# A change to a kernel

A Trainium2 kernel in raw Bass for eight cores. Each change is traced through the code before it is run; then its result is given, and at the end why.

## The inputs

From the reference program:

~~~python
D_MODEL = 1024
BATCH = 4
SEQ = 4096
DEPTH = 2
DEC_BATCH = 128
DEC_SEQ = 8
PAST_LEN = 8192
PAGE_SIZE = 128
N_HEADS = 16
N_KV_HEADS = 2
HEAD_DIM = 64
GROUP = N_HEADS // N_KV_HEADS
ATTN_WIDTH = N_HEADS * HEAD_DIM
KV_WIDTH = N_KV_HEADS * HEAD_DIM
CONV_DIM = D_MODEL
CONV_GROUPS = 16
CONV_WIDTH = 3
WINDOW = 128
BLOCK = 128
N_BUCKETS = 32
MAX_DISTANCE = 128
D_FF = 4 * D_MODEL
N_BRANCH = 2
N_MOD = 6
RMS_EPS = 1e-6
NEG_INF = -1e30
PROJ_COLS = 3 * CONV_DIM + ATTN_WIDTH + 2 * KV_WIDTH + N_BRANCH * D_MODEL
SPLITS = (CONV_DIM, 2 * CONV_DIM, 3 * CONV_DIM, 3 * CONV_DIM + ATTN_WIDTH,
          3 * CONV_DIM + ATTN_WIDTH + KV_WIDTH, 3 * CONV_DIM + ATTN_WIDTH + 2 * KV_WIDTH)
kernel_name = "hybrid_conv_swa_sink_decoder_step"
def setup_inputs(seed: int = 0) -> dict:
    key = jax.random.key(seed)
    ks = jax.random.split(key, 26)
    def nrm(k, shape, scale):
        return jax.random.normal(k, shape, jnp.float32) * scale
    buf = min(WINDOW, PAST_LEN)
    return {
        "x_prompt": nrm(ks[0], (BATCH, SEQ, D_MODEL), 1.0),
        "x_sample": nrm(ks[1], (DEC_BATCH, DEC_SEQ, D_MODEL), 1.0),
        "c_prompt": nrm(ks[2], (BATCH, D_MODEL), 1.0),
        "c_sample": nrm(ks[3], (DEC_BATCH, D_MODEL), 1.0),
        "state_conv": nrm(ks[4], (DEPTH, DEC_BATCH, CONV_WIDTH - 1, CONV_DIM), 1.0),
        "cache_k": nrm(ks[5], (DEPTH, DEC_BATCH, buf, N_KV_HEADS, HEAD_DIM), 1.0),
        "cache_v": nrm(ks[6], (DEPTH, DEC_BATCH, buf, N_KV_HEADS, HEAD_DIM), 1.0),
        "w_ada": nrm(ks[7], (DEPTH, D_MODEL, N_MOD * D_MODEL), 0.3 * D_MODEL ** -0.5),
        "b_ada": nrm(ks[8], (DEPTH, N_MOD * D_MODEL), 0.02),
        "g_pre1": 1.0 + nrm(ks[9], (DEPTH, D_MODEL), 0.05),
        "w_in": nrm(ks[10], (DEPTH, D_MODEL, PROJ_COLS), D_MODEL ** -0.5),
        "conv_w": nrm(ks[11], (DEPTH, CONV_WIDTH, CONV_DIM), CONV_WIDTH ** -0.5),
        "w_br_conv": nrm(ks[12], (DEPTH, CONV_DIM, D_MODEL), CONV_DIM ** -0.5),
        "w_br_attn": nrm(ks[13], (DEPTH, ATTN_WIDTH, D_MODEL), ATTN_WIDTH ** -0.5),
        "w_o": nrm(ks[14], (DEPTH, D_MODEL, D_MODEL), D_MODEL ** -0.5),
        "sinks": nrm(ks[15], (DEPTH, N_HEADS), 0.5),
        "g_post1": 1.0 + nrm(ks[16], (DEPTH, D_MODEL), 0.05),
        "g_pre2": 1.0 + nrm(ks[17], (DEPTH, D_MODEL), 0.05),
        "w_ff1": nrm(ks[18], (DEPTH, D_MODEL, D_FF), D_MODEL ** -0.5),
        "w_ff2": nrm(ks[19], (DEPTH, D_FF, D_MODEL), D_FF ** -0.5),
        "g_post2": 1.0 + nrm(ks[20], (DEPTH, D_MODEL), 0.05),
        "rel_table": nrm(ks[21], (N_BUCKETS, N_HEADS), 0.5),
    }
~~~

## The kernel

This version passes the check below. Parts that the changes do not touch are left out, as marked.

~~~python
import math
from contextlib import ExitStack
import numpy as np
import concourse.bass as bass
import concourse.mybir as mybir
from concourse.bass_utils import run_bass_kernel_spmd
F32 = mybir.dt.float32
BF16 = mybir.dt.bfloat16
AF = mybir.ActivationFunctionType
ALU = mybir.AluOpType
NCORES = 8
D = 1024
NCH = 8
DEPTH = 2
NPB = 18
NSEQ = 16
# ... lines 17 to 64 left out
    def done(self, ins, *keys):
        ins.then_inc(self.sem, self.step)
        self.n += self.step
        for key in keys:
            assert key not in self.at, (self.name, key)
            self.at[key] = self.n
class Engine:
# ... lines 72 to 74 left out
    def wait_ge(self, sig, *key):
        if sig.counted is None:
            return
        v = sig.counted[key]
        if v > self.passed.get(sig.name, 0):
            self.passed[sig.name] = v
            self.e.wait_ge(sig.sem, v)
T = 384
NTILE = 6
NWSLOT = 11
PER_PASS = 69
W_CG, W_KV, W_Q, W_GATE, W_BG, W_BRC, W_BRA, W_WO, W_FF1, W_FF2 = 0, 8, 9, 13, 21, 25, 29, 33, 37, 53
# ... lines 87 to 93 left out
        self.t, self.group, self.side = t, t // 2, t % 2
        self.has_s = t == NTILE - 1
        self.Tp = 256 if self.has_s else 384
        self.slot = 1 + 3 * self.side
    def lo(self, l):
        return 128 if self.t == 0 and l == 1 else 0
# ... lines 100 to 103 left out
TL = [Tile(t) for t in range(NTILE)]
def slice_of(kind, m):
    if kind in ("cg", "xc"):
        return W_CG + m, 0 if kind == "cg" else 1
    if kind in ("k", "v"):
        return W_KV, 0 if kind == "k" else 1
    first = {"q": W_Q, "gate": W_GATE, "bg": W_BG, "brc": W_BRC, "bra": W_BRA, "wo": W_WO, "ff1": W_FF1}[kind]
    return first + m // 2, m % 2
def following(t, l):
    if l + 1 < DEPTH:
        return t, l + 1
    return (t + 2, 0) if t + 2 < NTILE else None
def norm_chain(t, l, which, at):
# ... lines 117 to 119 left out
    for c in range(NCH):
        out.append((at["res"][c], ("res", which, t, l, c)))
        if nxt and c > 1:
            out.append((at["res"][c], ("sq", pre) + nxt + (c - 2,)))
    if nxt:
        out += [(at["res"][7], ("sq", pre) + nxt + (6,)), (at["res"][7], ("sq", pre) + nxt + (7,))]
        out.append((at["pre"], ("rms", pre) + nxt))
        for c in range(NCH):
            out.append((at["nrm"][c], ("nrm", pre) + nxt + (c,)))
# ... lines 129 to 133 left out
def woven(units, extras):
    out, extras = [], list(extras)
    for end, steps in units:
        out += steps
        while extras and extras[0][0] <= end:
            out.append(extras.pop(0)[1])
    return out + [s for _, s in extras]
def dense_block(t, l, kinds, first=0):
    return [(first + i, [("dense", t, l, kind, m)]) for i, (kind, m) in enumerate(kinds)]
def head_block(t, l, kinds, first=0):
    four = tuple(kinds[:4])
    return [(first + 1, [("four", t, l, four, 0)]), (first + 3, [("four", t, l, four, 1)])] + dense_block(t, l, kinds[4:], first + 4)
def pair(t, l, kind, m):
    return [("four", t, l, ((kind, m), (kind, m + 1)), part) for part in range(2)]
def ff2_block(t, l, ms, first=0):
    out = []
    for i, m in enumerate(ms):
# ... lines 151 to 161 stand in the diff
        return [("sc",) + u + (kb,), ("ex",) + u + (kb,), ("pr",) + u + (kb,)]
    events = [score(units[0], 0), score(units[0], 1)]
    for i, u in enumerate(units):
        more = i + 1 < len(units)
        events.append(score(units[i + 1], 0) if more else [])
# ... lines 167 to 173 stand in the diff
        out.append(s)
        out += late
        late = []
        done += w
        while i < len(events) and done * len(events) >= (i + 0.5) * total:
            out += events[i][:-1]
# ... lines 180 to 182 left out
def make_plan():
    plan = [("sq", "pre1", 0, 0, c) for c in range(NCH)] + [("rms", "pre1", 0, 0)]
    plan += [("mod", 0, "sc1"), ("mod", 0, "sh1")]
# ... lines 186 to 188 left out
    cgxc = [(kind, m) for m in range(NCH) for kind in ("cg", "xc")]
    ff1 = [("ff1", m) for m in range(32)]
    for group in range(NTILE // 2):
        for l in range(DEPTH):
            a, b = 2 * group, 2 * group + 1
            def mods(n):
                return [("mod",) + MODS[l, n]] if group == 0 and (l, n) in MODS else []
            last = (group - 1, 1) if l == 0 else (group, 0)
            for t in (a, b):
                p = head_block(t, l, [("q", m) for m in range(6)])
# ... lines 199 to 205 stand in the diff
                if t == a:
                    extras = first_b if last[0] < 0 else norm_chain(2 * last[0] + 1, last[1], "post2", AT_GATE)
# ... lines 208 to 216 stand in the diff
                p += dense_block(t, l, [("bra", m) for m in range(NCH)], 4)
                wo = [(13, pair(t, l, "wo", 0))]
                for m in range(2, NCH):
                    wo.append((12 + m, [("dense", t, l, "wo", m)] + ([("stat", "post1", t, l, m - 2)])))
                wo[-1][1].append(("stat", "post1", t, l, 6))
                plan += woven(p + wo, norm_chain(a, l, "post1", AT_WO) if t == b else [])
            plan += mods(4)
            for t in (a, b):
                plan += woven(head_block(t, l, ff1[:20]), norm_chain(b, l, "post1", AT_FF1) if t == a else [])
            plan += mods(5)
            for t in (a, b):
                plan += woven(dense_block(t, l, ff1[20:]) + ff2_block(t, l, range(2), 12), [])
            plan += mods(6)
            for t in (a, b):
                plan += woven(ff2_block(t, l, range(2, 4)), [])
            plan += mods(7)
            for t in (a, b):
                plan += woven(ff2_block(t, l, range(4, 8)), norm_chain(a, l, "post2", AT_FF2) if t == b else [])
            plan += mods(8)
    b = NTILE - 1
    end = {"rms": 0, "res": (0,) * 8}
    return plan + [s for _, s in norm_chain(b, DEPTH - 1, "post2", end)]
PLAN = make_plan()
def weight_order():
    out, seen = [], set()
    def use(key):
        if key not in seen:
            seen.add(key)
            out.append(key)
    for s in PLAN:
        if s[0] == "mod":
            for i in range(4):
                use(("mod", s[1], s[2], i))
        elif s[0] == "dense":
            use(("pass", TL[s[1]].group, s[2], slice_of(s[3], s[4])[0]))
        elif s[0] == "four":
            for kind, m in s[3]:
                use(("pass", TL[s[1]].group, s[2], slice_of(kind, m)[0]))
# ... lines 255 to 260 stand in the diff
    def din(name, shape):
        return nc.dram_tensor(name, list(shape), F32, kind="ExternalInput").ap()
    def dout(name, shape):
        return nc.dram_tensor(name, list(shape), F32, kind="ExternalOutput").ap()
    xin = din("xin", [NTILE, 128, NCH, T])
    xh_d = din("xh", [128, NCH, 128])
# ... lines 267 to 280 left out
    yout = dout("yout", [NTILE, 128, NCH, T])
# ... lines 282 to 288 left out
    def sb(name, shape, dt):
        return es.enter_context(nc.sbuf_tensor(name, list(shape), dt))
    signals = {}
    def signal(name, step=1):
        s = Signal(es.enter_context(nc.semaphore(name)), name, step, None if counts is None else counts[name])
        signals[name] = s
        return s
    xT = [sb("xT%d" % s, [128, NCH, T], F32) for s in range(2)]
    hu = [sb("hu%d" % s, [128, NCH * T + NCH * (T + 2)], BF16) for s in range(2)]
    big = [sb("big%d" % s, [128, 32, T], BF16) for s in range(2)]
    sqr2 = sb("sqr2", [128, 4, T], BF16)
    sqr = [sqr2[:, 2 * s:2 * s + 2, :] for s in range(2)]
    tmpc = sqr2[:].rearrange("p a t -> p (a t)").bitcast(F32).rearrange("p (u t) -> p u t", u=2)
    rstd = [sb("rstd%d" % s, [128, T], F32) for s in range(2)]
    hb = [h[:, 0:NCH * T].rearrange("p (c t) -> p c t", c=NCH) for h in hu]
    u_p = [h[:, NCH * T:NCH * T + NCH * (T + 2)].rearrange("p (c t) -> p c t", c=NCH) for h in hu]
    mixed = [h[:, 0:2 * NCH * T].bitcast(F32).rearrange("p (c t) -> p c t", c=NCH) for h in hu]
    att = sb("att", [128, 5120], F32)
# ... lines 307 to 309 left out
    xpre = [att[:, 0:NCH * T].rearrange("p (c t) -> p c t", c=NCH),
            big[0][:, 8:24, :].rearrange("p c t -> p (c t)").bitcast(F32).rearrange("p (c t) -> p c t", c=NCH)]
    tmpn = att[:, 3072:4608].rearrange("p (u t) -> p u t", u=4)
    kvout = [None, att[:, 4608:4864], att[:, 4864:5120]]
    bdmf = att[:, 0:128]
    identf = att[:, 128:256]
# ... lines 316 to 321 left out
    bflat = big[1].rearrange("p c t -> p (c t)")
    xh = bflat[:, 3072:5120].bitcast(F32).rearrange("p (c t) -> p c t", c=NCH)
    hh = bflat[:, 5120:6144].rearrange("p (c t) -> p c t", c=NCH)
    sqh = bflat[:, 6144:7168].rearrange("p (c t) -> p c t", c=NCH)
    rstdh = bflat[:, 7168:7424].bitcast(F32)
    cgh = bflat[:, 7424:7456].bitcast(F32).rearrange("p (c t) -> p c t", c=NCH)
    tmph = bflat[:, 7680:9728].bitcast(F32).rearrange("p (c t) -> p c t", c=NCH)
# ... lines 329 to 335 stand in the diff
    pack = sb("pack", [128, 361], F32)
    vecsT, cinT, es_t, hmask = pack[:, 0:208], pack[:, 208:344], pack[:, 344:360], pack[:, 360:361]
    u_s = sb("u_s", [128, NCH, NSEQ, 10], BF16)
    ustl = sb("ustl", [128, NCH, 32], F32)
    utail = sb("utail", [128, NCH, 2], F32)
    ucarry = sb("ucarry", [128, DEPTH, NCH, 2], BF16)
# ... lines 342 to 348 stand in the diff
    pall = es.enter_context(nc.psum_tensor("pall", [128, 4096], F32))
    BANK_D, BANK_O = 6, 7
    def bank(i):
        return pall[:, i * 512:(i + 1) * 512]
    ps_full = signal("ps_full")
# ... lines 354 to 359 stand in the diff
    xh_here, pack_here, setup_here = signal("xh_here", 16), signal("pack_here", 16), signal("setup_here", 16)
    ck_here, cv_here, sc_here = signal("ck_here", 16), signal("cv_here", 16), signal("sc_here", 16)
    y_out = [[signal("y_out%d%d" % (s, h), 16) for h in range(4)] for s in range(2)]
    kv_out, cache_out, convp_out, convs_out = signal("kv_out", 16), signal("cache_out", 16), signal("convp_out", 16), signal("convs_out", 16)
    def wsource(key):
        if key[0] == "mod":
            return w_ada[key[1], PARTS[key[2]][1] // 2 + key[3]]
        _, _, l, i = key
        if i < W_BRC:
            return w_in[l, i]
        if i < W_BRA:
            return w_brc[l, i - W_BRC]
        if i < W_WO:
            return w_bra[l, i - W_BRA]
        if i < W_FF1:
            return w_o[l, i - W_WO]
        if i < W_FF2:
            return w_ff1[l, i - W_FF1]
        return w_ff2[l, i - W_FF2]
    def wview(k, kch):
        return wslot[:, k % NWSLOT, :].rearrange("p (c e) -> p c e", c=kch)
    def row(gofs, l):
        return l * 104 + gofs
    def lo_of(which, t, l):
        return 0 if which == "pre1" else TL[t].lo(l)
    def x_of(which, t, l):
        return xpre[TL[t].side] if which == "pre1" and l == 0 and t >= 2 else xT[TL[t].side]
    def wait_x(eng, which, t, l, c):
        if which == "pre1" and l == 0:
            if t >= 2:
                eng.wait_ge(xpre_here[TL[t].side][c // 4], t)
            else:
                eng.wait_ge(x_here[TL[t].side][c // 4], t)
# ... lines 393 to 396 left out
    def square_of(which, t, m):
        s = TL[t].side
        if which == "post1":
            return big[s][:, 16 + m, :]
        if which == "pre2":
            return big[s][:, 24 + m, :]
        if which == "pre1":
            return big[s][:, m, :]
        return sqr[s][:, m % 2, :]
    AFFINE = {"pre1": (0, 1), "pre2": (3, 4)}
    GAIN = {"wo": (2, "ga1", "post1"), "ff2": (5, "ga2", "post2")}
# ... lines 408 to 413 stand in the diff
    last_unit = {key: [u for u in att_units if (u[0] // 2, u[1]) == key][-1] for key in first_unit}
    def tensor_program(pe):
        emptied = {}
        ring = {"dense": 0}
        held = {"attention": False}
        def next_bank():
            ring["dense"] += 1
            return 2 + ring["dense"] % 4 if held["attention"] else ring["dense"] % 6
        def claim(b):
            if b in emptied:
                pe.wait_ge(emptied[b][0], *emptied[b][1])
        def mm(out, lhsT, rhs, start, stop, **kw):
            return pe.e.matmul(out, lhsT=lhsT, rhs=rhs, start=start, stop=stop, **kw)
        def slice_here(k):
            pe.wait_ge(w_here[k % NWSLOT], k)
        def h_ready(which, t, l, c):
            pe.wait_ge(v_norm, "hb", which, t, l, c)
        def operand(kind, t, l, c, lo):
            s = TL[t].side
            if kind == "brc":
                pe.wait_ge(v_evac, "conv", t, l, c)
                return big[s][:, 16 + c, lo:T]
            if kind == "bra":
                pe.wait_ge(v_att, "fo", t, l, len(TL[t].units(l)) - 1)
                return big[s][:, 24 + c, lo:T]
            if kind == "wo":
                pe.wait_ge(v_evac, "merge", t, l, c)
                return big[s][:, c, lo:T]
            h_ready("pre2" if kind == "ff1" else "pre1", t, l, c)
            return hb[s][:, c, lo:T]
        def freed(kind, t, l, m):
            if kind == "xc":
                return (v_u, ("u", t, l, m))
            if kind in ("brc", "bra"):
                return (v_evac, (kind, t, l, m))
            if kind in ("wo", "ff2") and TL[t].has_s:
                return (v_evac, (kind, t, l, m))
# ... lines 451 to 453 left out
        def dense(t, l, kind, m):
# ... lines 455 to 467 left out
        def four(t, l, tiles, part):
            g = TL[t]
            if part == 0:
                held["four"] = [next_bank() for _ in tiles]
# ... lines 472 to 474 left out
                for (kind, m), b in zip(tiles, held["four"]):
# ... lines 476 to 484 left out
        def ff2(t, l, m, half):
# ... lines 486 to 529 left out
        def halo_norm():
            claim(BANK_O)
            for c in range(NCH):
                pe.wait_ge(a_sq, "h")
                ins = mm(bank(BANK_O)[:, 0:128], ones_m[:], sqh[:, c, :], c == 0, c == NCH - 1)
            ps_full.done(ins, ("h_stats",))
            emptied[BANK_O] = (a_norm, ("h_ln",))
        def halo_u():
            b = next_bank()
            claim(b)
            pe.wait_ge(a_norm, "hh")
            for part in range(2):
                for m in range(NCH):
                    k = WINDEX["pass", 0, 0, W_CG + m]
                    slice_here(k)
                    for c in range(NCH):
                        o = (part * NCH + m) * 2
                        ins = mm(bank(b)[:, o:o + 2], wview(k, 8)[:, c, part * 128:(part + 1) * 128], hh[:, c, 126:128], c == 0, c == NCH - 1)
            ps_full.done(ins, ("h_u",))
            bank_of["h_u"] = b
            emptied[b] = (v_u, ("h_u",))
        def halo_kv():
            b = next_bank()
            claim(b)
            k = WINDEX["pass", 0, 0, W_KV]
            wv = wview(k, 8)
            for c in range(NCH):
                mm(bank(b)[:, 0:128], wv[:, c, 0:128], hh[:, c, :], c == 0, c == NCH - 1)
            for c in range(NCH):
                ins = mm(bank(b)[:, 128:256], hh[:, c, :], wv[:, c, 128:256], c == 0, c == NCH - 1)
            ps_full.done(ins, ("h_kv",))
            bank_of["h_kv"] = b
            emptied[b] = (v_evac, ("h_v",))
        def stat(which, t, l, m):
            b = BANK_D + TL[t].side
            lo = lo_of(which, t, l)
            if m == 0:
                claim(b)
            pe.wait_ge(a_sq, which, t, l, m)
            ins = mm(bank(b)[:, lo:T], ones_m[:], square_of(which, t, m)[:, lo:T], m == 0, m == NCH - 1)
# ... lines 570 to 591 stand in the diff
            qv = big[g.side][:, 24 + 4 * quad:28 + 4 * quad, j * 128:(j + 1) * 128]
            if first_unit[g.group, l] == (t, l, n):
                held["attention"] = True
            claim(0)
            claim(1)
            pe.wait_ge(a_evac, "q", t, l, 4 * quad + 3)
            pe.wait_ge(a_evac, "k", t, l, 0)
            if g.side == 0 and j == 0 and g.group > 0:
                pe.wait_ge(v_u, "kvcopy", g.group - 1, l)
            if g.is_s(j) and kb == 0:
                pe.wait_ge(ck_here, l)
                for sq in range(NSEQ):
                    for gq in range(2):
                        p0, p1 = gq * 64, (gq + 1) * 64
                        ins = mm(bank(gq)[:, sq * 32:(sq + 1) * 32], kcT[p0:p1, sq, :], qv[p0:p1, :, sq * 8:sq * 8 + 8], True, True, skip_group_check=True)
            else:
                for gq in range(2):
                    p0, p1 = gq * 64, (gq + 1) * 64
                    ins = mm(bank(gq), kT[p0:p1, l, g.slot + j - 1 + kb, :], qv[p0:p1], True, True)
            ps_full.done(ins, ("sc", t, l, n, kb))
            emptied[0] = emptied[1] = (a_att, ("ex", t, l, n, kb))
        def weigh(t, l, n):
# ... lines 614 to 616 left out
            claim(BANK_D)
            for kb in range(2):
                pe.wait_ge(v_att, "pr", t, l, n, kb)
                for gq in range(2):
                    ins = mm(bank(BANK_D)[gq * 64:(gq + 1) * 64, :], ones64[:], pt[:, kb, gq], kb == 0, kb == 1)
            ps_full.done(ins, ("D", t, l, n))
            emptied[BANK_D] = (v_att, ("fd", t, l, n))
            claim(BANK_O)
            pe.wait_ge(v_evac, "v", t, l)
            if g.is_s(j):
                pe.wait_ge(cv_here, l)
                for gq in range(2):
                    mm(bank(BANK_O)[gq * 64:(gq + 1) * 64, :], vtm[:, l, 6, gq * 64:(gq + 1) * 64], pt[:, 1, gq], True, False, skip_group_check=True)
                po = bank(BANK_O).rearrange("p (c q) -> p c q", c=4)
# ... lines 631 to 641 left out
        def mod(l, part):
            b = next_bank()
            claim(b)
            pe.wait_ge(a_set, "scT")
            for i in range(4):
                k = WINDEX["mod", l, part, i]
                slice_here(k)
                wv = wview(k, 8)
                for mt in range(2):
                    m = 2 * i + mt
                    for c in range(NCH):
                        ins = mm(bank(b)[:, m * 17:(m + 1) * 17], wv[:, c, mt * 128:(mt + 1) * 128], scT[:, c, :], c == 0, c == NCH - 1)
                ps_full.done(ins, ("w", k), *([("mod", l, part)] if i == 3 else []))
            bank_of["mod", l, part] = b
            emptied[b] = (v_set, ("mod", l, part))
        pe.wait_ge(v_set, "rell")
        for kb in range(2):
            for b in range(4):
                pv = bank(4 * kb + b).rearrange("p (h i) -> p h i", i=32)
                for i in range(32):
                    o = (127, 255)[kb] - (32 * b + i)
                    lw = frevb0[:, o:o + 128] if o % 2 == 0 else frevb1[:, o - 1:o - 1 + 128]
                    mm(pv[:, :, i], lw, relh, True, False)
                    ins = mm(pv[:, :, i], lw, rell, False, True)
                ps_full.done(ins, ("E", kb, b))
                emptied[4 * kb + b] = (a_set, ("Etab", kb, b))
        pe.wait_ge(v_set, "ones")
        for s in PLAN:
            if s[0] == "dense":
                dense(*s[1:])
            elif s[0] == "four":
                four(*s[1:])
            elif s[0] == "ff2":
                ff2(*s[1:])
            elif s[0] == "v":
                v_tokens(*s[1:])
            elif s[0] == "kvout":
                kv_tokens(*s[1:])
            elif s[0] == "stat":
                stat(*s[1:])
# ... lines 682 to 689 stand in the diff
                weigh(*s[1:])
            elif s[0] == "mod":
                mod(*s[1:])
            elif s[0] == "h_norm":
                halo_norm()
            elif s[0] == "h_u":
# ... lines 696 to 698 left out
    def scalar_program(act):
# ... lines 700 to 707 left out
        def rms(which, t, l):
            s, lo = TL[t].side, lo_of(which, t, l)
            act.wait_ge(ps_full, "stats", which, t, l)
# ... lines 711 to 713 left out
            a_norm.done(e.activation(out=rstd[s][:, lo:T], in_=bank(BANK_D + s)[:, lo:T], func=AF.Ln, bias=epsc[:, 0:1]), ("ln", which, t, l))
            act.wait_ge(a_norm, "ln", which, t, l)
            a_norm.done(e.activation(out=rstd[s][:, lo:T], in_=rstd[s][:, lo:T], func=AF.Exp, scale=-0.5), ("rstd", which, t, l))
        def scaled(t, l, kind, m):
            g, lo = TL[t], TL[t].lo(l)
            kg, part, which = GAIN[kind]
            pv = bank(bank_of[kind, t, l, m])
            act.wait_ge(ps_full, kind, t, l, m)
            act.wait_ge(v_set, "der", l, part)
            a_sq.done(e.activation(out=square_of(which, t, m)[:, lo:T], in_=pv[:, lo:T], func=AF.Square), (which, t, l, m))
            a_evac.done(e.activation(out=mixed[g.side][:, m, lo:g.Tp], in_=pv[:, lo:g.Tp], func=AF.Identity, scale=der[:, l, kg, m, 0:1]), (kind, t, l, m))
        def evac(t, l, kind, m):
            g, lo, s = TL[t], TL[t].lo(l), TL[t].side
            if kind in ("xc", "brc", "bra"):
# ... lines 728 to 730 left out
            act.wait_ge(ps_full, kind, t, l, m)
            pv = bank(bank_of[kind, t, l, m])
            if kind == "cg":
                if m % 2 in tmpc_user:
                    act.wait_ge(v_u, "u", *tmpc_user[m % 2])
                tmpc_user[m % 2] = (t, l, m)
                ins = copy(tmpc[:, m % 2, :], pv[:, 0:T])
            elif kind == "k":
                if g.side == 1 and g.group > 0:
                    act.wait_ge(v_u, "kvcopy", g.group - 1, l)
# ... lines 741 to 752 left out
        def kv_block(l, j):
            act.wait_ge(ps_full, "kvout", l, j)
# ... lines 755 to 757 left out
        def exps(t, l, n, kb):
# ... lines 759 to 761 left out
            act.wait_ge(ps_full, "sc", t, l, n, kb)
# ... lines 763 to 769 left out
        def halo_norm():
            act.wait_ge(xh_here, "xh")
            a_sq.done(e.activation(out=sqh, in_=xh, func=AF.Square), ("h",))
            act.wait_ge(ps_full, "h_stats")
# ... lines 774 to 777 left out
            act.wait_ge(v_set, "der", 0, "sh1")
# ... lines 779 to 781 left out
        act.wait_ge(pack_here, "pack")
        a_set.done(e.activation(out=scT[:].rearrange("p c n -> p (c n)"), in_=cinT, func=AF.Silu), ("scT",))
        a_set.done(e.activation(out=es_t, in_=es_t, func=AF.Exp), ("es",))
        for kb in range(2):
            for b in range(4):
                act.wait_ge(ps_full, "E", kb, b)
                a_set.done(e.activation(out=Etab[:, kb, :, 32 * b:32 * b + 32], in_=bank(4 * kb + b).rearrange("p (h i) -> p h i", i=32), func=AF.Exp), ("Etab", kb, b))
        act.wait_ge(v_set, "eps")
        for s in PLAN:
# ... lines 791 to 809 left out
            elif s[0] == "h_u":
                act.wait_ge(ps_full, "h_u")
                a_evac.done(copy(cgh, bank(bank_of["h_u"])[:, 0:16].rearrange("p (c t) -> p c t", t=2)), ("h_cg",))
            elif s[0] == "h_kv":
                act.wait_ge(ps_full, "h_kv")
                a_evac.done(copy(kT[:, 0, 0, :], bank(bank_of["h_kv"])[:, 0:128]), ("h_k",))
    def vector_program(dve):
        e = dve.e
        tmpn_user, pt_user, held = {}, {}, {"ff1": None}
        def tt(out, a, b, op):
            return e.tensor_tensor(out=out, in0=a, in1=b, op=op)
        def cp(out, in_):
            return e.tensor_copy(out=out, in_=in_)
        def ts(out, in0, s, op):
            return e.tensor_scalar(out=out, in0=in0, scalar1=s, scalar2=None, op0=op)
# ... lines 825 to 828 left out
        def normed(which, t, l, c, i):
# ... lines 830 to 839 left out
            dve.wait_ge(v_set, "der", l, PART_OF[ka])
            dve.wait_ge(v_set, "der", l, PART_OF[kb])
# ... lines 842 to 844 left out
            if g.has_s:
                sv = seqs(tv[:, g.Tp:T])
                dve.wait_ge(v_norm, "t", which, t, l, c)
                dve.wait_ge(v_set, "der", l, PART_OF[ka])
                v_norm.done(tt(sv, sv, by_seq(l, ka, c), ALU.mult), ("ts", which, t, l, c))
                dve.wait_ge(v_norm, "ts", which, t, l, c)
                dve.wait_ge(v_set, "der", l, PART_OF[kb])
                v_norm.done(tt(seqs(hb[1][:, c, g.Tp:T]), sv, by_seq(l, kb, c), ALU.add), ("hb", which, t, l, c))
        def residual(which, t, l, c):
# ... lines 854 to 858 left out
            if g.has_s:
                dve.wait_ge(v_evac, kind, t, l, c)
            if which == "post1" and l == 0:
                dve.wait_ge(x_here[g.side][c // 4], t)
# ... lines 863 to 865 left out
        def scaled_sample(l, kind, m):
            t = NTILE - 1
            kg, part, _ = GAIN[kind]
            dve.wait_ge(a_evac, kind, t, l, m)
            v_evac.done(tt(seqs(mixed[1][:, m, 256:T]), seqs(bank(bank_of[kind, t, l, m])[:, 256:T]), by_seq(l, kg, m), ALU.mult), (kind, t, l, m))
        def gated(t, l, m):
            g = TL[t]
            dve.wait_ge(ps_full, "xc", t, l, m)
            dve.wait_ge(a_evac, "cg", t, l, m)
            pv, cg = bank(bank_of["xc", t, l, m]), tmpc[:, m % 2, :]
            if not g.has_s:
                v_u.done(tt(u_p[g.side][:, m, 2:2 + T], pv[:, 0:T], cg, ALU.mult), ("u", t, l, m))
                return
            Tp = g.Tp
            if m == 0:
                dve.wait_ge(sc_here, l)
                v_u.done(cp(u_s[:, :, :, 0:2], ustl[:].rearrange("p c (s r) -> p c s r", r=2)), ("us", l))
                if l > 0:
                    dve.wait_ge(convp_out, l - 1)
            v_u.done(tt(u_p[g.side][:, m, 2:2 + Tp], pv[:, 0:Tp], cg[:, 0:Tp], ALU.mult))
            v_u.done(tt(utail[:, m, :], pv[:, Tp - 2:Tp], cg[:, Tp - 2:Tp], ALU.mult))
            v_u.done(tt(u_s[:, m, :, 2:10], seqs(pv[:, Tp:T]), seqs(cg[:, Tp:T]), ALU.mult))
            dve.wait_ge(v_u, "us", l)
            v_u.done(tt(ustl[:, m, :].rearrange("p (s r) -> p s r", r=2), seqs(pv[:, Tp:T])[:, :, 6:8], seqs(cg[:, Tp:T])[:, :, 6:8], ALU.mult), ("u", t, l, m))
        def evac(t, l, kind, m):
            g, lo, s = TL[t], TL[t].lo(l), TL[t].side
            if kind == "xc":
                gated(t, l, m)
            elif kind == "brc":
                dve.wait_ge(ps_full, "brc", t, l, m)
                dve.wait_ge(a_evac, "gate", t, l, m)
                v_evac.done(tt(big[s][:, m, lo:T], bank(bank_of["brc", t, l, m])[:, lo:T], big[s][:, m, lo:T], ALU.mult), ("brc", t, l, m))
            elif kind == "bra":
                dve.wait_ge(ps_full, "bra", t, l, m)
                dve.wait_ge(a_evac, "gate", t, l, 8 + m)
                v_evac.done(tt(big[s][:, 8 + m, lo:T], bank(bank_of["bra", t, l, m])[:, lo:T], big[s][:, 8 + m, lo:T], ALU.mult), ("bra", t, l, m))
                dve.wait_ge(v_evac, "bra", t, l, m)
                v_evac.done(tt(big[s][:, m, lo:T], big[s][:, m, lo:T], big[s][:, 8 + m, lo:T], ALU.add), ("merge", t, l, m))
            elif kind == "wo" and g.has_s:
                scaled_sample(l, "wo", m)
            elif kind == "ff1":
                if held["ff1"]:
                    squared(*held["ff1"])
                held["ff1"] = (t, l, m)
        def squared(t, l, m):
            s, lo = TL[t].side, TL[t].lo(l)
            dve.wait_ge(a_evac, "ff1", t, l, m)
# ... lines 913 to 929 stand in the diff
            v_u.done(cp(ucarry[:, l], u_p[g.side][:, :, T:T + 2]), ("carry", t, l))
        def values(t, l):
            g = TL[t]
            dve.wait_ge(ps_full, "v", t, l)
            v_evac.done(cp(vtm[:, l, g.slot:g.slot + 3, :].rearrange("p a b -> p (a b)"), bank(bank_of["v", t, l])[:, 0:T]), ("v", t, l))
        def probs(t, l, n, kb):
# ... lines 936 to 938 left out
            if u in pt_user and pt_user[u] != (t, l, n):
                dve.wait_ge(ps_full, "O", *pt_user[u])
# ... lines 941 to 946 left out
            if g.is_s(j) and kb == 0:
                for gq in range(2):
                    ins = tt(out[:, gq].rearrange("p c (s i) -> p s c i", i=8), ev[:, gq * 512:(gq + 1) * 512].rearrange("p (s c i) -> p s c i", c=4, i=8),
                             tab[:, gq, :, 0:8].unsqueeze(1).to_broadcast([128, 16, 4, 8]), ALU.mult)
# ... lines 951 to 953 left out
            ins = tt(out, ev.rearrange("p (g c q) -> p g c q", g=2, c=4), tab, ALU.mult)
            v_att.done(ins, ("raw",) + name if masked else name)
            if masked:
                dve.wait_ge(v_att, "raw", *name)
                flat = out.rearrange("p g c q -> p (g c) q")
                if g.is_s(j):
                    v_att.done(tt(flat, flat, bdm[:].unsqueeze(1).to_broadcast([128, 8, 128]), ALU.mult), name)
                else:
                    v_att.done(ts(flat, flat, hmask, ALU.mult), name)
        def denominator(t, l, n):
            j, quad = TL[t].units(l)[n]
            dve.wait_ge(ps_full, "D", t, l, n)
            dve.wait_ge(a_set, "es")
            if TL[t].group == 2:
                dve.wait_ge(kv_out, l, 2)
            v_att.done(tt(rD[:, unit_index[t, l, n] % 2], bank(BANK_D).rearrange("p (c q) -> p c q", c=4),
                          es_t[:, l * 8 + 4 * quad:l * 8 + 4 * quad + 4].unsqueeze(2).to_broadcast([128, 4, 128]), ALU.add), ("fd", t, l, n))
        def attended(t, l, n):
            j, quad = TL[t].units(l)[n]
            dve.wait_ge(ps_full, "O", t, l, n)
# ... lines 974 to 990 stand in the diff
            dve.wait_ge(v_evac, "v", 2 * group + 1, l)
            dve.wait_ge(a_evac, "k", 2 * group + 1, l, 0)
            v_u.done(cp(vtm[:, l, 0, :], vtm[:, l, 6, :]))
            v_u.done(cp(kT[:, l, 0, :], kT[:, l, 6, :]), ("kvcopy", group, l))
        def mod(l, part):
            k, r, gofs, form = PARTS[part]
            dst = der[:, l, k]
            dve.wait_ge(ps_full, "mod", l, part)
            dve.wait_ge(pack_here, "pack")
            name = ("der", l, part)
            v_set.done(tt(dst, bank(bank_of["mod", l, part])[:, 0:NCH * 17].rearrange("p (m n) -> p m n", n=17),
                          vecsT[:, row(56, l) + r:row(56, l) + r + 8].unsqueeze(2).to_broadcast([128, NCH, 17]), ALU.add),
                       ("mod", l, part), *([name] if form == "b" else []))
            if form == "b":
                return
            gvec = vecsT[:, row(gofs, l):row(gofs, l) + 8].unsqueeze(2).to_broadcast([128, NCH, 17])
            dve.wait_ge(v_set, "mod", l, part)
            if form == "a":
                v_set.done(ts(dst, dst, 1.0, ALU.add), ("one", l, part))
                dve.wait_ge(v_set, "one", l, part)
            v_set.done(tt(dst, dst, gvec, ALU.mult), name)
        v_set.done(e.memset(epsc[:], EPS), ("eps",))
        v_set.done(e.memset(ones_m[:], 1.0 / 1024.0))
        v_set.done(e.memset(ones64[:], 1.0), ("ones",))
        v_set.done(e.memset(ucarry[:], 0.0), ("ucarry",))
        dve.wait_ge(setup_here, "setup")
        v_set.done(cp(relh, relx), ("relh",))
        v_set.done(cp(frevb0, frev[:, 0:382]))
# ... lines 1019 to 1025 stand in the diff
            if s[0] == "dense":
                evac(*s[1:])
            elif s[0] == "four" and s[4] == 1:
                for kind, m in s[3]:
                    evac(s[1], s[2], kind, m)
            elif s[0] == "ff2":
# ... lines 1032 to 1034 left out
                if s[4] == 1 and TL[s[1]].has_s:
                    scaled_sample(s[2], "ff2", s[3])
            elif s[0] == "v":
                values(*s[1:])
            elif s[0] == "res":
                residual(*s[1:])
            elif s[0] == "nrm":
                normed(*s[1:], i_norm)
# ... lines 1043 to 1048 stand in the diff
                probs(*s[1:])
            elif s[0] == "fd":
# ... lines 1051 to 1058 stand in the diff
                mod(*s[1:])
            elif s[0] == "h_norm":
                dve.wait_ge(xh_here, "xh")
                dve.wait_ge(a_norm, "h_rstd")
                v_norm.done(tt(tmph, xh, rstdh.unsqueeze(1).to_broadcast([128, NCH, 128]), ALU.mult), ("h_t",))
            elif s[0] == "h_u":
                dve.wait_ge(a_evac, "h_cg")
                v_u.done(tt(ucarry[:, 0], bank(bank_of["h_u"])[:, 16:32].rearrange("p (c t) -> p c t", t=2), cgh, ALU.mult), ("h_u",))
                dve.wait_ge(v_u, "h_u")
            elif s[0] == "h_kv":
                dve.wait_ge(a_evac, "h_k")
# ... lines 1070 to 1085 stand in the diff
            cs = slice(4 * half, 4 * half + 4)
            sig.done(e.dma_start(out=buf[:, cs, :], in_=xin[t, :, cs, :]), (t,))
        setup_here.done(e.dma_start(out=att[:, 0:655], in_=setup), ("setup",))
        pack_here.done(e.dma_start(out=pack[:], in_=lasting), ("pack",))
        for half in range(2):
            load(x_here[0][half], xT[0], 0, half)
        sp.wait_ge(w_here[7], 7)
        xh_here.done(e.dma_start(out=xh, in_=xh_d), ("xh",))
        for half in range(2):
            load(x_here[1][half], xT[1], 1, half)
        sc_here.done(e.dma_start(out=ustl[:].rearrange("p c t -> p (c t)"), in_=sconv[0]), (0,))
        for s in PLAN:
# ... lines 1098 to 1102 left out
            elif s[0] == "nrm" and s[1] == "pre1" and s[3] == 0 and s[2] >= 2 and s[4] == 7:
                t = s[2]
                for half in range(2):
                    for q in (2 * half, 2 * half + 1):
                        sp.wait_ge(y_out[TL[t].side][q], t - 2)
                    load(x_here[TL[t].side][half], xT[TL[t].side], t, half)
            elif s[0] == "res" and s[1] == "post2" and s[3] == 1 and s[4] % 2 == 1:
                t, c = s[2], s[4]
                sp.wait_ge(v_norm, "x", "post2", t, 1, c)
                y_out[TL[t].side][c // 2].done(e.dma_start(out=yout[t, :, c - 1:c + 1, :], in_=xT[TL[t].side][:, c - 1:c + 1, :]), (t,))
            elif s[0] == "ff2" and s[2] == 1 and s[3:] == (7, 1) and TL[s[1]].side == 0 and s[1] + 3 < NTILE:
                sp.wait_ge(ps_full, "ff2", s[1], 1, 7)
                for half in range(2):
                    load(xpre_here[1][half], xpre[1], s[1] + 3, half)
            elif s[0] == "kvout":
                l, j = s[1], s[2]
                sp.wait_ge(a_evac, "kvout", l, j)
                kv_out.done(e.dma_start(out=kvp[l] if j == 1 else kvsn[l], in_=kvout[j]), (l, j))
            elif s[0] == "carry" and s[1] == NTILE - 1:
                l = s[2]
                sp.wait_ge(v_u, "u", NTILE - 1, l, 7)
# ... lines 1124 to 1136 left out
        for s in range(2):
            for q in range(4):
                sp.wait_ge(y_out[s][q], NTILE - 2 + s)
    with es:
        with nc.Block() as block:
            @block.tensor
            def _(e):
                tensor_program(Engine(e))
            @block.scalar
            def _(e):
                scalar_program(Engine(e))
            @block.vector
            def _(e):
                vector_program(Engine(e))
            @block.gpsimd
            def _(e):
                gpsimd_program(Engine(e))
            @block.sync
            def _(e):
# ... lines 1156 to 1163 left out
def _prep(x_prompt, x_sample, c_prompt, c_sample, state_conv, cache_k, cache_v,
# ... lines 1165 to 1199 left out
    vecsT = np.ascontiguousarray(vecs.T)
# ... lines 1201 to 1270 left out
~~~

## The check

Each version is built for the chip and then run in the instruction-level simulator with its race detector on. The run must end, and the outputs must be finite and agree with the reference within bounds. A version can fail by a data race, a semaphore race, a deadlock, NaN or inf, wrong values, a read of memory that it has not written, or a refusal by the build. The simulator fills memory that was never written with NaN and refuses most reads of bytes that still belong to an earlier tile. The race detector takes semaphore waits and drains, with what follows from them, as order. Queue order serves between TensorE's matmuls and transposes, except in the row-tile case below; on another engine it does not order a compute instruction's write after an earlier compute instruction's read, whatever the distance. It also counts as data races, when nothing orders them, two engines on one PSUM bank and 32-partition quadrant, reads included; two matmuls from different row tiles of one tiling mode into one bank and quadrant; and two Pool instructions in which different Q7 cores both read or both write the same 16 partitions, the cores being counted from each operand's start partition. A wait on an engine's compute instruction covers its earlier compute instructions. Most reads of SBUF or PSUM bytes last written under another tensor's name are refused, padding included.

## Change 1, to the kernel above

~~~diff
--- before.py
+++ after.py
@@ -151,11 +151,27 @@
         out.append((first + 4 * i + 1, [("ff2", t, l, m, 0)] + ([("stat", "post2", t, l, m - 1)] if m else [])))
         out.append((first + 4 * i + 3, [("ff2", t, l, m, 1)]))
     return out
-def conv_block(t, l):
-    out = [("dense", t, l, "bg", 0)]
-    for m in range(1, NCH):
-        out += [("dense", t, l, "bg", m), ("conv", t, l, m - 1)]
-    return out + [("conv", t, l, 7)] + pair(t, l, "brc", 0) + [("dense", t, l, "brc", m) for m in range(2, NCH)]
+def conv_work(a, b, l):
+    gates = [(t, m) for t in (a, b) for m in range(NCH)]
+    out, waiting = [("head", b, l)], []
+    def b_g():
+        t, m = gates.pop(0)
+        out.extend([("taps", t, l, m), ("dense", t, l, "bg", m)])
+        waiting.append(("conv", t, l, m))
+        if len(waiting) > 1:
+            out.append(waiting.pop(0))
+    for m in range(NCH):
+        out += [("dense", b, l, "cg", m), ("dense", b, l, "xc", m)]
+        for _ in range((1, 1, 2, 1, 2, 1, 1, 2)[m]):
+            b_g()
+    out.append(("carry", b, l))
+    for m in range(NCH):
+        if gates:
+            b_g()
+        elif waiting:
+            out.append(waiting.pop(0))
+        out.append(("dense", a, l, "brc", m))
+    return out + pair(b, l, "brc", 0) + [("dense", b, l, "brc", m) for m in range(2, NCH)]
 def attention_events(a, b, l):
     units = [(t, l, n) for t in (a, b) for n in range(len(TL[t].units(l)))]
     def score(u, kb):
@@ -167,7 +183,7 @@
         events.append([("wd",) + u] + (score(units[i + 1], 1)[:1] if more else []) + [("fd",) + u] + (score(units[i + 1], 1)[1:] if more else []) + [("fo",) + u])
     return events
 def with_attention(work, events):
-    cost = [{"conv": 3, "mod": 10, "carry": 0}.get(s[0], 8) for s in work]
+    cost = [{"conv": 0, "taps": 0, "mod": 10, "carry": 0, "head": 0}.get(s[0], 8) for s in work]
     out, done, total, late = [], 0, sum(cost), []
     i = 0
     for s, w in zip(work, cost):
@@ -199,7 +215,7 @@
                 kv = [("dense", t, l, "k", 0), ("v", t, l)]
                 if TL[t].has_s:
                     kv += [("kvout", l, 1), ("kvout", l, 2)]
-                p += [(7, kv + ([("diag", group, l)] if t == b else []))] + dense_block(t, l, [("gate", m) for m in range(12)], 8)
+                p += [(7, kv)] + dense_block(t, l, [("gate", m) for m in range(12)], 8)
                 if t == 0 and l == 0:
                     p.append((19, [("h_kv",)]))
                 extras = []
@@ -208,9 +224,8 @@
                 plan += woven(p, extras)
             plan += mods(1)
             plan += [("dense", a, l, "q", m) for m in (6, 7)]
-            work = [("dense", a, l) + s for s in cgxc] + ([("h_u",)] if a == 0 and l == 0 else []) + [("carry", a, l)]
-            work += [("dense", b, l, "q", m) for m in (6, 7)] + [("dense", b, l) + s for s in cgxc] + [("carry", b, l)]
-            work += mods(2) + conv_block(a, l) + conv_block(b, l) + mods(3)
+            work = [("dense", a, l) + s for s in cgxc] + ([("h_u",)] if a == 0 and l == 0 else []) + [("head", a, l), ("carry", a, l)]
+            work += [("dense", b, l, "q", m) for m in (6, 7)] + mods(2) + conv_work(a, b, l) + mods(3)
             plan += with_attention(work, attention_events(a, b, l)) + [("kvcopy", group, l)]
             for t in (a, b):
                 p = dense_block(t, l, [("gate", m) for m in range(12, 16)])
@@ -255,6 +270,20 @@
         elif s[0] == "ff2":
             use(("pass", TL[s[1]].group, s[2], W_FF2 + 2 * s[3] + s[4]))
     return out
+def used_up(s):
+    if s[0] == "mod":
+        return [("mod", s[1], s[2], i) for i in range(4)]
+    if s[0] == "kvout":
+        return [("pass", NTILE // 2 - 1, s[1], W_KV)] if s[2] == 2 else []
+    if s[0] not in ("dense", "four", "ff2", "v") or TL[s[1]].side == 0:
+        return []
+    head = ("pass", TL[s[1]].group, s[2])
+    if s[0] == "v":
+        return [] if TL[s[1]].has_s else [head + (W_KV,)]
+    if s[0] == "ff2":
+        return [head + (W_FF2 + 2 * s[3] + s[4],)]
+    tiles = [s[3:]] if s[0] == "dense" else s[3] if s[4] == 1 else []
+    return [head + (slice_of(kind, m)[0],) for kind, m in tiles if kind not in ("k", "v") and slice_of(kind, m)[1] == 1]
 WORDER = weight_order()
 WINDEX = {key: k for k, key in enumerate(WORDER)}
 def emit(nc, counts):
@@ -329,7 +358,8 @@
     kT = sb("kT", [128, DEPTH, 7, 128], BF16)
     vtm = sb("vtm", [128, DEPTH, 7, 128], BF16)
     Etab = sb("Etab", [128, 2, 16, 128], BF16)
-    diag = sb("diag", [128, 24, 128], BF16)
+    cvout = sb("cvout", [128, 3, T], F32)
+    cvtmp = sb("cvtmp", [128, T], F32)
     der = sb("der", [128, DEPTH, 6, NCH, 17], F32)
     kcT = sb("kcT", [128, NSEQ, 128], BF16)
     vc = sb("vc", [128, NSEQ, 128], BF16)
@@ -342,7 +372,6 @@
     scT = sb("scT", [128, NCH, 17], BF16)
     ones_m = sb("ones_m", [128, 128], BF16)
     ones64 = sb("ones64", [128, 64], BF16)
-    identb = sb("identb", [128, 128], BF16)
     bdm = sb("bdm", [128, 128], BF16)
     epsc = sb("epsc", [128, 1], F32)
     wslot = sb("wslot", [128, NWSLOT, 8 * WCOLS], BF16)
@@ -354,6 +383,7 @@
     a_evac, a_sq, a_norm, a_att, a_set = signal("a_evac"), signal("a_sq"), signal("a_norm"), signal("a_att"), signal("a_set")
     v_evac, v_norm, v_u = signal("v_evac"), signal("v_norm"), signal("v_u")
     v_att, v_mlp, v_set = signal("v_att"), signal("v_mlp"), signal("v_set")
+    p_conv = signal("p_conv")
     w_here = [signal("w_here%d" % i, 16) for i in range(NWSLOT)]
     x_here = [[signal("x_here%d%d" % (s, h), 16) for h in range(2)] for s in range(2)]
     xpre_here = [[signal("xpre_here%d%d" % (s, h), 16) for h in range(2)] for s in range(2)]
@@ -408,6 +438,8 @@
     PART_OF = {0: "sc1", 1: "sh1", 3: "sc2", 4: "sh2"}
     bank_of = {}
     att_units = [s[1:] for s in PLAN if s[0] == "wd"]
+    taps_at = [s[1:] for s in PLAN if s[0] == "taps"]
+    taps_index = {s[1:]: i for i, s in enumerate([s for s in PLAN if s[0] == "taps"])}
     unit_index = {u: i for i, u in enumerate(att_units)}
     first_unit = {(t // 2, l): n for t, l, n in reversed(att_units)}
     first_unit = {key: [u for u in att_units if (u[0] // 2, u[1]) == key][0] for key in first_unit}
@@ -570,22 +602,6 @@
             if m == NCH - 1:
                 ps_full.done(ins, ("stats", which, t, l))
                 emptied[b] = (a_norm, ("ln", which, t, l))
-        def conv(t, l, m):
-            g = TL[t]
-            lo, Tp = g.lo(l), g.Tp
-            b = next_bank()
-            claim(b)
-            pe.wait_ge(v_u, "u", t, l, m)
-            pe.wait_ge(v_u, "carry", t, l)
-            pe.wait_ge(v_set, "diag", g.group, l)
-            for j in range(3):
-                ins = mm(bank(b)[:, lo:Tp], diag[:, j * 8 + m, :], u_p[g.side][:, m, lo + j:j + Tp], j == 0, j == 2)
-            if g.has_s:
-                for j in range(3):
-                    ins = mm(bank(b)[:, Tp:T].rearrange("p (s i) -> p s i", i=8), diag[:, j * 8 + m, :], u_s[:, m, :, j:j + 8], j == 0, j == 2)
-            ps_full.done(ins, ("conv", t, l, m))
-            bank_of["conv", t, l, m] = b
-            emptied[b] = (v_evac, ("conv", t, l, m))
         def scores(t, l, n, kb):
             g = TL[t]
             j, quad = g.units(l)[n]
@@ -682,8 +698,6 @@
             elif s[0] == "rms" and s[1] in ("pre1", "pre2"):
                 for m in range(NCH):
                     stat(*s[1:], m)
-            elif s[0] == "conv":
-                conv(*s[1:])
             elif s[0] == "sc":
                 scores(*s[1:])
             elif s[0] == "wd":
@@ -913,17 +927,16 @@
             v_mlp.done(tt(big[s][:, m, lo:T], big[s][:, m, lo:T], big[s][:, m, lo:T], ALU.mult), (t, l, m))
         def convolved(t, l, m):
             s, lo = TL[t].side, TL[t].lo(l)
-            dve.wait_ge(ps_full, "conv", t, l, m)
+            dve.wait_ge(p_conv, "conv", t, l, m)
             dve.wait_ge(a_evac, "bg", t, l, m)
-            v_evac.done(tt(big[s][:, 16 + m, lo:T], bank(bank_of["conv", t, l, m])[:, lo:T], big[s][:, 16 + m, lo:T], ALU.mult), ("conv", t, l, m))
+            v_evac.done(tt(big[s][:, 16 + m, lo:T], cvout[:, taps_index[t, l, m] % 3, lo:T], big[s][:, 16 + m, lo:T], ALU.mult), ("conv", t, l, m))
+        def head(t, l):
+            v_u.done(cp(u_p[TL[t].side][:, :, 0:2], ucarry[:, l]), ("head", t, l))
         def carry(t, l):
             g = TL[t]
             dve.wait_ge(v_u, "u", t, l, 7)
-            ins = cp(u_p[g.side][:, :, 0:2], ucarry[:, l])
             if g.has_s:
-                v_u.done(ins, ("carry", t, l))
                 return
-            v_u.done(ins, ("head", t, l))
             if t == 0:
                 v_u.done(ts(u_p[0][:, :, 128:130], u_p[0][:, :, 128:130], hmask, ALU.mult))
             dve.wait_ge(v_u, "head", t, l)
@@ -974,17 +987,6 @@
             dve.wait_ge(a_att, "rD", t, l, n)
             v_att.done(tt(big[TL[t].side][:, 24 + 4 * quad:28 + 4 * quad, j * 128:(j + 1) * 128], bank(BANK_O).rearrange("p (c q) -> p c q", c=4),
                           rD[:, unit_index[t, l, n] % 2], ALU.mult), ("fo", t, l, n))
-        def diagonals(group, l):
-            if (group, l) != (0, 0):
-                last = (2 * group + 1, 0) if l else (2 * group - 1, 1)
-                dve.wait_ge(ps_full, "conv", *last, 7)
-            dve.wait_ge(v_set, "identb")
-            dve.wait_ge(pack_here, "pack")
-            for j in range(3):
-                for c in range(NCH):
-                    col = row(32, l) + j * 8 + c
-                    ins = ts(diag[:, j * 8 + c, :], identb[:], vecsT[:, col:col + 1], ALU.mult)
-            v_set.done(ins, ("diag", group, l))
         def kv_copy(group, l):
             if group == 2:
                 return
@@ -1019,7 +1021,6 @@
         v_set.done(cp(frevb1, frev[:, 1:383]))
         dve.wait_ge(v_set, "relh")
         v_set.done(tt(rell, relx, relh, ALU.subtract), ("rell",))
-        v_set.done(cp(identb[:], identf), ("identb",))
         v_set.done(cp(bdm[:], bdmf), ("bdm",))
         i_norm = 0
         for s in PLAN:
@@ -1043,6 +1044,8 @@
                 i_norm += 1
             elif s[0] == "conv":
                 convolved(*s[1:])
+            elif s[0] == "head":
+                head(*s[1:])
             elif s[0] == "carry":
                 carry(*s[1:])
             elif s[0] == "pr":
@@ -1051,8 +1054,6 @@
                 denominator(*s[1:])
             elif s[0] == "fo":
                 attended(*s[1:])
-            elif s[0] == "diag":
-                diagonals(*s[1:])
             elif s[0] == "kvcopy":
                 kv_copy(*s[1:])
             elif s[0] == "mod":
@@ -1070,16 +1071,53 @@
                 v_evac.done(cp(vtm[:, 0, 0, :], bank(bank_of["h_kv"])[:, 128:256]), ("h_v",))
     def gpsimd_program(pool):
         e = pool.e
-        for k, key in enumerate(WORDER):
+        issued = {"n": 0}
+        cv_user = {}
+        def next_slice():
+            k = issued["n"]
+            if k >= len(WORDER):
+                return
+            issued["n"] += 1
             if k >= NWSLOT:
                 pool.wait_ge(ps_full, "w", k - NWSLOT)
-            w_here[k % NWSLOT].done(e.dma_start(out=wslot[:, k % NWSLOT, :], in_=wsource(key)), (k,))
+            w_here[k % NWSLOT].done(e.dma_start(out=wslot[:, k % NWSLOT, :], in_=wsource(WORDER[k])), (k,))
             for l in range(DEPTH):
-                if key == (("pass", 0, 0, W_FF1), ("pass", 2, 0, W_FF1 - 1))[l]:
+                if WORDER[k] == (("pass", 0, 0, W_FF1), ("pass", 2, 0, W_FF1 - 1))[l]:
                     if l > 0:
                         pool.wait_ge(ps_full, "O", NTILE - 1, l - 1, 5)
                     ck_here.done(e.dma_start(out=kcT[:].rearrange("p s t -> p (s t)"), in_=ckT[l]), (l,))
                     cv_here.done(e.dma_start(out=vc[:].rearrange("p s t -> p (s t)"), in_=cvk[l]), (l,))
+        def taps(t, l, m):
+            g, lo = TL[t], TL[t].lo(l)
+            i = taps_index[t, l, m]
+            cvt = cvout[:, i % 3, :]
+            w = [vecsT[:, row(32 + 8 * j, l) + m:row(32 + 8 * j, l) + m + 1] for j in range(3)]
+            pool.wait_ge(pack_here, "pack")
+            pool.wait_ge(v_u, "u", t, l, m)
+            pool.wait_ge(v_u, "head" if g.side else "carry", t, l)
+            if i % 3 in cv_user:
+                pool.wait_ge(v_evac, "conv", *cv_user[i % 3])
+            cv_user[i % 3] = (t, l, m)
+            parts = [(cvt[:, lo:g.Tp], [u_p[g.side][:, m, lo + j:j + g.Tp] for j in range(3)], "p")]
+            if g.has_s:
+                parts.append((cvt[:, g.Tp:T].rearrange("p (s i) -> p s i", i=8), [u_s[:, m, :, j:j + 8] for j in range(3)], "s"))
+            for out, u, which in parts:
+                tmp = cvtmp[:, g.Tp:T].rearrange("p (s i) -> p s i", i=8) if which == "s" else cvtmp[:, lo:g.Tp]
+                p_conv.done(e.tensor_scalar(out=out, in0=u[0], scalar1=w[0], scalar2=None, op0=ALU.mult), (which, "a", t, l, m))
+                for j in (1, 2):
+                    if j == 2 or i > 0:
+                        pool.wait_ge(p_conv, *((which, 1, t, l, m) if j == 2 else ("conv",) + taps_at[i - 1]))
+                    p_conv.done(e.tensor_scalar(out=tmp, in0=u[j], scalar1=w[j], scalar2=None, op0=ALU.mult), (which, "b%d" % j, t, l, m))
+                    pool.wait_ge(p_conv, which, "b%d" % j, t, l, m)
+                    p_conv.done(e.tensor_tensor(out=out, in0=out, in1=tmp, op=ALU.add), (which, j, t, l, m), *([("conv", t, l, m)] if j == 2 and (which == "s" or not g.has_s) else []))
+        for _ in range(NWSLOT):
+            next_slice()
+        for s in PLAN:
+            if s[0] == "taps":
+                taps(*s[1:])
+            for key in used_up(s):
+                next_slice()
+        assert issued["n"] == len(WORDER)
     def sync_program(sp):
         e = sp.e
         def load(sig, buf, t, half):
~~~

### Trace

1. The diff, hunk by hunk.
   - `conv_block` becomes `conv_work`: tile b's cg/xc interleaved with both tiles' bg, plus new steps `head` and `taps`.
   - Costs in `with_attention` change; only the places of attention events move.
   - `diag` steps leave the plan.
   - `work`: `mods(2)` moves from behind b's cg/xc to before `conv_work`, and `head` is split from `carry`.
   - `used_up` is new: weight slices whose last use is a given step.
   - SBUF: `diag` and `identb` out, `cvout` [128,3,384] and `cvtmp` [128,384] fp32 in.
   - Semaphore `p_conv` is new, with tables `taps_at` and `taps_index`.
   - TensorE loses `conv`, its bank and its waits.
   - VectorE: `convolved` reads `cvout`, `head` is new, and `diagonals` and the `identb` copy go.
   - Pool: the slice loop becomes `next_slice`, called 11 times and then from a walk over `PLAN` that also runs `taps`.

2. Space. Removed: 24*128*2 = 6144 B and 128*2 = 256 B per partition. Added: 3*384*4 = 4608 B and 384*4 = 1536 B, together 6144 B. The total falls by 256 B, so space closes.

3. Operands of `taps`. Inputs are bf16 `u_p` or `u_s`, scalars are fp32 `[P, 1]` columns of `vecsT`, and outputs are fp32 SBUF. No PSUM operand occurs, and the Trainium skill forbids Pool PSUM. Each `cvout` range is written by `(which, "a", ...)` before the add, and `cvtmp` by each `b` step before the add reads it. Nothing unwritten is read.

4. Order within `taps`. The add for j=1 waits for `b1`, which is later than `a`. The second tmp write waits for `(which, 1)`. The first tmp write waits for the previous call's `conv`, when i > 0. For the s part at j=1 it takes a different range of `cvtmp` from the p part. The `cvout` slot is guarded by `pool.wait_ge(v_evac, "conv", *cv_user[i % 3])`. These close.

5. Old waits that went with `conv`. Its waits on u and carry reappear as `pool.wait_ge(v_u, "u", ...)` and `"head" if g.side else "carry"`. VectorE now waits `p_conv` instead of `ps_full`. Data dependence is kept.

6. Is `head(b, l)` ordered after `carry(a, l)` wrote `ucarry`? `head` has no wait of its own; both run on VectorE, and the Trainium skill says a same-engine read-after-write there is not made safe by the pipeline flush. An attention event between them may supply a wait, as through `dve.wait_ge(v_att, "raw", *name)`. This stays a possible race on `ucarry`. Whether the first pass ever arrives at it depends on the steps between `carry(a)` and `head(b)`, which in `work` are b's q6, q7 and `mods(2)`.

7. Weight order around the moved `mods(2)`, group 0, l = 0. Does `(0, 2)` lie in `MODS`? Its lines are left out. The printed consumers bound it: `scaled` for wo waits `der ga1`, and `norm_chain(a, l, "post1", AT_WO)`, woven into b's wo, holds the pre2 `nrm` steps, where `normed` waits for the parts of `AFFINE["pre2"]`, sc2 and sh2. So ga1, sc2 and sh2 of layer 0 must appear before `mods(4)`. The printed plan start has only sc1 and sh1. In the loop body the places before are `mods(1)`, `mods(2)` and `mods(3)`, each giving one part. Three parts fill three places unless hidden lines place one elsewhere, so `(0, 2)` is present on that reading.

8. Slice indices. After `mods(1)`, `("dense", a, l, "q", 6)` first uses W_Q+3; call its index k0. Then a's cg/xc first use W_CG+0 to W_CG+7, indices k0+1 to k0+8. `h_u` adds no slice, and b's q6 and q7 reuse k0. Next in the new plan is the `mod` of `mods(2)`, whose `use(("mod", s[1], s[2], i))` takes k0+9, k0+10, k0+11 and k0+12. BG follows at k0+13.

9. Loading these with `NWSLOT = 11`. `next_slice` does `pool.wait_ge(ps_full, "w", k - NWSLOT)`.
   - mod i=0, k0+9, waits for index k0-2, a gate slice released by b's head part.
   - mod i=1, k0+10, waits for index k0-1, used before Q3: the `mods(1)` part's last slice, released there.
   - mod i=2, k0+11, waits for k0, W_Q+3, released by b's q7, ahead of the mod.
   - mod i=3, k0+12, waits for k0+1, W_CG+0.

10. When is W_CG+0 released? It holds cg 0 and xc 0, and b still needs it: `conv_work` starts its loop with `("dense", b, l, "cg", 0), ("dense", b, l, "xc", 0)`. `used_up` agrees: it returns nothing for side 0 and names this slice only at b's xc 0. The "w" increment itself sits in the left-out body of `dense`, yet it cannot precede b's read without overwriting live weights. On TensorE, b's xc 0 stands behind `mods(2)`.

11. Follow TensorE into `mod`. For i=3 `slice_here(k)` waits `w_here[k % NWSLOT]` for k = k0+12. That DMA is issued only after "w" of k0+1, raised by a matmul later in the same TensorE program. TensorE waits for Pool, and Pool for TensorE. `with_attention` inserts events but keeps the order of `work`, so nothing moves xc 0 ahead.

12. Is Pool's walk any help? By its count, the k0+1 releases through b's q7 give 11 + k0+1 issues, so the last issued is index k0+11. Index k0+12 is called for after the mod step in `PLAN` and still waits for k0+1. The cycle holds with either count. In the old plan `mods(2)` stood behind all of b's cg/xc, so W_CG+0 was already free.

13. A second ordering fault sits behind it: the four releases credited to the mod step call `next_slice` for indices that wait on W_CG+0 to W_CG+3, so Pool would stop ahead of its first `taps`, while VectorE's `conv` of a, m=0 waits for that tap. It is not reached.

14. Ranking. VectorE's `mod` waits `ps_full` of the unfinished mod, so `head(b)` from step 6 never runs in the first pass. The stall in group 0, layer 0 is independent of schedule, given `(0, 2)` in `MODS`. The forecast is that TensorE stops at the fourth slice of `mods(2)`, Pool at "w" of W_CG+0, and the run does not end.

Verdict before the run: it deadlocks (chance of passing: 7 in 100).

### Result

The version deadlocked.

~~~text
DeadlockException: Deadlock detected!
simulate(): machine quiescent with 5 timeline(s) still parked — deadlock:
  Core 0: PE waits for PL, PL waits for PE.
  Core 0: PE is stuck at I-1653 (EventSemaphore, just before kernel.py:458): w_here1 (Sem114) is 48 and must be >= 64. PL I-27291 (DMACopy, kernel.py:1083) would add 16, but comes 1 instruction after I-27290, where PL is stuck; 38 more instructions would add to it.
  Core 0: PL is stuck at I-27290 (EventSemaphore, just before kernel.py:1083): ps_full (Sem100) is 99 and must be >= 105. PE I-1669 (Matmult, kernel.py:458) would add 1, but comes 16 instructions after I-1653, where PE is stuck; 1707 more instructions would add to it.
  Core 0: ACT is stuck at I-19656 (EventSemaphore, just before kernel.py:781): v_att (Sem109) is 13 and must be >= 14. DVE I-23208 (TensorTensor, kernel.py:834) would add 1, but comes 7 instructions after I-23201, where DVE is stuck; 278 more instructions would add to it.
  Core 0: SP is stuck at I-29299 (EventSemaphore, just before kernel.py:1125): v_att (Sem109) is 13 and must be >= 92. DVE I-23208 (TensorTensor, kernel.py:834) would add 1, but comes 7 instructions after I-23201, where DVE is stuck; 278 more instructions would add to it.
  Core 0: DVE is stuck at I-23201 (EventSemaphore, just before kernel.py:834): ps_full (Sem100) is 99 and must be >= 100. PE I-1669 (Matmult, kernel.py:458) would add 1, but comes 16 instructions after I-1653, where PE is stuck; 1707 more instructions would add to it.
~~~

## Trying a fix

Steps 9 to 12 found it: w_here1 at 64 is index 34 (k0 = 22), the fourth `mods(2)` slice; Pool's 105 is the release of index 23, W_CG+0. The mod needs a place with no slice outstanding: beside `mods(1)`. Step 6's missing `ucarry` wait is mended too.

~~~diff
--- before.py
+++ after.py
@@ -223,8 +223,8 @@
                     extras = first_b if last[0] < 0 else norm_chain(2 * last[0] + 1, last[1], "post2", AT_GATE)
                 plan += woven(p, extras)
-            plan += mods(1)
+            plan += mods(1) + mods(2)
             plan += [("dense", a, l, "q", m) for m in (6, 7)]
             work = [("dense", a, l) + s for s in cgxc] + ([("h_u",)] if a == 0 and l == 0 else []) + [("head", a, l), ("carry", a, l)]
-            work += [("dense", b, l, "q", m) for m in (6, 7)] + mods(2) + conv_work(a, b, l) + mods(3)
+            work += [("dense", b, l, "q", m) for m in (6, 7)] + conv_work(a, b, l) + mods(3)
             plan += with_attention(work, attention_events(a, b, l)) + [("kvcopy", group, l)]
             for t in (a, b):
@@ -932,4 +932,6 @@
             v_evac.done(tt(big[s][:, 16 + m, lo:T], cvout[:, taps_index[t, l, m] % 3, lo:T], big[s][:, 16 + m, lo:T], ALU.mult), ("conv", t, l, m))
         def head(t, l):
+            if TL[t].side:
+                dve.wait_ge(v_u, "carry", t - 1, l)
             v_u.done(cp(u_p[TL[t].side][:, :, 0:2], ucarry[:, l]), ("head", t, l))
         def carry(t, l):
~~~

Before `mods(2)` every earlier slice is now released, so releases follow `WORDER` again: CG 0 to 7, BG, BRC. At most 10 slices are outstanding, below 11, and each Pool wait names a slice just released, ahead of later taps. The wait in `head` orders the read of `ucarry` after `carry(a)`. No space is added. The remaining risk is a race in `taps`, or an order that the removed TensorE waits supplied to left-out lines. Chance of passing: 80 in 100.

The patched version passed the check.

The run bears out the cause: with `mods(2)` beside `mods(1)` no wait closes a cycle, and the fault is cured (in the check; the patched version was not run on a chip). The patch gives up the place of `mods(2)` inside `work`, among the attention events; beside `mods(3)` would also leave no slice outstanding. That condition, which the try says the mod needs, is sufficient but stricter than the rule: an earlier slice may be outstanding if its release does not depend on a load or a tap that Pool issues only after waiting for it. No run tested the wait in `head` alone, so its need is not proven.

## Why change 1 failed

Eleven weight slots form a ring: slice k is loaded only after `pool.wait_ge(ps_full, "w", k - NWSLOT)`. So the last reader of slice k - 11 has to stand on TensorE ahead of the first reader of slice k. Before the change `mods(2)` followed b's cg/xc, and that protected it.

The rule comes from the code and the message. A chip would hang too: the Trainium skill, in "Debugging Trainium Hangs", lists unsatisfiable waits as a cause.

The trace in hindsight. The forecast was right; steps 8 to 11 decided it, with k0 = 22.

Step 9 is false in "a gate slice released by b's head part": k0-2 is 20, the third slice of `mods(1)` (18 to 21); the gates are 12 to 17. The verdict does not depend on it.

Step 7 rested on the left-out `MODS`, and step 10 partly on the left-out body of `dense`; the stalled wait agrees with both.

Step 13's second fault was not reached. The patched version lacks it, because the slices of `mods(2)` are now first used, and released, when no earlier slice is outstanding. Step 6's doubt about `ucarry` is not settled: VectorE stopped before `head(b)` in the failing run, and the patched version adds the wait.

To carry over. When work using ring-buffered weights is moved in a plan, recompute the first-use indices and check that slice k minus the ring size has its last reader earlier on the consuming engine. Check too that the loader never waits for a slice whose release depends on work behind that wait.
